# A change to a kernel

A Trainium2 kernel in raw Bass. Each change is traced through the code before it is run; then its result is given, and at the end why.

## The inputs

From the reference program:

~~~python
D_MODEL = 1024
BATCH = 1
SEQ = 256
DEPTH = 2
GRID_W = 64
CTX_LEN = 256
EPS = 1e-6
F32 = jnp.float32
SSD_HEADS = 8
SSD_HEAD_DIM = 64
SSD_INNER = SSD_HEADS * SSD_HEAD_DIM
SSD_GROUPS = 2
SSD_STATE = 128
SSD_CHUNK = 128
SSD_CONV = 3
SSD_GN = SSD_GROUPS * SSD_STATE
SSD_XB = SSD_INNER + SSD_GN
SSD_CONV_DIM = SSD_XB + SSD_GN
ATTN_HEADS = 8
ATTN_KV_HEADS = 2
ATTN_HEAD_DIM = 64
ATTN_Q_PER_KV = ATTN_HEADS // ATTN_KV_HEADS
ATTN_INNER = ATTN_HEADS * ATTN_HEAD_DIM
ATTN_KV_INNER = ATTN_KV_HEADS * ATTN_HEAD_DIM
ATTN_BLOCK = 128
ATTN_SCALE = ATTN_HEAD_DIM ** -0.5
ROPE_THETA = 10000.0
ROPE_AXIS_DIM = ATTN_HEAD_DIM // 2
HY_WIDTH = 512
HY_CONV = 3
HY_BANDS = 16
HY_EMB = 1 + 2 * HY_BANDS
HY_HIDDEN = 64
HY_FAST_DECAY_PCT = 0.3
HY_SLOW_DECAY_PCT = 1.5
HY_TARGET = 1e-2
D_MIX = SSD_INNER + ATTN_INNER + HY_WIDTH
D_FF = ((8 * D_MODEL // 3 + 255) // 256) * 256
N_MOD = 6
OFF_K = 0
OFF_V = OFF_K + ATTN_KV_INNER
OFF_XB = OFF_V + ATTN_KV_INNER
~~~

The reference program's inputs, by name, type and shape:

~~~text
x: float32 [1, 256, 1024]
c: float32 [1, 1024]
ctx: float32 [1, 256, 1024]
c_ctx: float32 [1024]
w_mod: float32 [2, 1024, 6144]
b_mod: float32 [2, 6144]
norm1_g: float32 [2, 1024]
w_in: float32 [2, 1024, 3856]
ssd_conv_w: float32 [2, 3, 1024]
ssd_conv_b: float32 [2, 1024]
ssd_a_log: float32 [2, 2, 8]
ssd_dt_bias: float32 [2, 2, 8]
ssd_d: float32 [2, 8]
ssd_norm_g: float32 [2, 512]
q_norm_g: float32 [2, 64]
k_norm_g: float32 [2, 64]
attn_norm_g: float32 [2, 512]
hy_conv_w: float32 [2, 3, 1536]
hy_conv_b: float32 [2, 1536]
hy_w1: float32 [2, 33, 64]
hy_b1: float32 [2, 64]
hy_freq: float32 [2, 64]
hy_w2: float32 [2, 64, 64]
hy_b2: float32 [2, 64]
hy_w3: float32 [2, 64, 1024]
hy_bias: float32 [2, 512]
hy_norm_g: float32 [2, 512]
w_out: float32 [2, 1536, 1024]
norm2_g: float32 [2, 1024]
w_gu: float32 [2, 1024, 5632]
w_down: float32 [2, 2816, 1024]
final_g: float32 [1024]
~~~

## The kernel

This version passes the check below. Parts that the changes do not touch are left out, as marked.

~~~python
import numpy as np
import concourse.bass as bass
from concourse import mybir
from contextlib import ExitStack
F32 = mybir.dt.float32
F32R = mybir.dt.float32r
ACT = mybir.ActivationFunctionType
ALU = mybir.AluOpType
AX_X = mybir.AxisListType.X
P = 128
D = 1024
L = 256
T = 2 * L
DEPTH = 2
KD = D // P
EPS = 1e-6
HEADS, HD = 8, 64
QKW = (HEADS + 2) * HD
GN = 256
NFREQ = 4
DFF = 2816
MODB = 6 * KD
CW = 256
OFF_K, OFF_XB, OFF_DT, OFF_C, OFF_Q, OFF_Z, OFF_HY = 0, 256, 1024, 1040, 1296, 1808, 2320
V_BMOD, V_N1, V_N2, V_SSDG, V_ATTG, V_HYG, V_SCB, V_HCB, V_FIN = 0, 48, 56, 64, 68, 72, 76, 84, 96
NA = 104
V_SCW, V_HCW, V_C, V_CC = NA, NA + 24, NA + 60, NA + 68
NB = 76
NV = NA + NB
W_IN = ([("xbc", OFF_XB + CW * i, i) for i in range(3)] + [("xbc", OFF_C, 3)]
# ... lines 31 to 33 left out
FFN = [(0, 6), (6, 5)]
STAGES = [("in", 15, 15), ("out", 8, 4), ("gu0", 12, 12), ("down0", 8, 4), ("gu1", 10, 10), ("down1", 8, 4)]
def plan():
    at, g, q = {}, 0, 0
    for l in range(DEPTH):
        for name, chunks, pairs in STAGES:
            at[l, name] = (g, q)
            g, q = g + chunks, q + pairs
    return at
PLAN = plan()
LAST_CHUNK = PLAN[DEPTH - 1, "down1"][0] + 7
HALF = 4 * CW
SMALL_LOADS = 48
CONV_CHUNKS = sum(kind in ("xbc", "hy") for kind, _, _ in W_IN)
CONV_BANK = (5, 6, 7, 0)
MODS = DEPTH * MODB // 2
MODS_BEFORE, MODS_IN = 11, 15
PV_BEFORE = (0, 8 * T // P)
def ffn_at(l, part):
    return l * sum(n for _, n in FFN) + sum(n for _, n in FFN[:part])
def constants():
# ... lines 55 to 80 left out
    row, col = np.repeat(np.arange(L // 64), 64).astype(f4), np.tile(np.arange(64), L // 64).astype(f4)
# ... lines 82 to 86 left out
def backbone(nc, x, c, ctx_in, c_ctx, w_mod, b_mod, norm1_g, w_in, ssd_conv_w, ssd_conv_b, ssd_a_log,
# ... lines 88 to 90 left out
    with ExitStack() as stack:
        base = (nc.sbuf_base + 63) // 64 * 64
        KB = 1024
        def at(name, kb, shape, dt=F32):
            return nc.alloc_sbuf_tensor_at(name, [P] + shape, dt, offset=base + int(kb * KB))
        def sem(name):
            return stack.enter_context(nc.semaphore(name))
        xT = at("xT", 0, [KD, T])
# ... lines 99 to 105 left out
        spec = at("spec", 172, [5, 512])
# ... lines 107 to 113 left out
        vecT = at("vecT", 198, [DEPTH, NV])
        modv = at("modv", 199.5, [DEPTH, MODB, 2])
        amod = at("amod", 200.25, [DEPTH, 2, KD, 2])
        qkg = at("qkg", 200.5, [DEPTH, 2, HD])
        wdt = at("wdt", 201.5, [8, 16])
        wdt_hi, wdt_lo = at("wdt_hi", 202, [8, 16], F32R), at("wdt_lo", 202.5, [8, 16], F32R)
        bc16 = at("bc16", 203, [DEPTH, 3, 16])
        cact = at("cact", 203.5, [KD, 2])
        hyc = at("hyc", 203.625, [4])
        (dtr, dab, dmx, dt, adt, cs, ncs, tot, wst, ecs, etot) = (
            at(n, 203.75 + 0.25 * i, [4, 16]) for i, n in enumerate(
                ("dtr", "dab", "dmx", "dt", "adt", "cs", "ncs", "tot", "wst", "ecs", "etot")))
        st4 = at("st4", 206.5, [4])
        sm = at("sm", 206.5625, [3, 16])
        rs40 = at("rs40", 206.8125, [4, 10])
        eps1 = at("eps1", 207, [1])
        t_w1, t_w2, t_w3 = at("t_w1", 48, [HD]), at("t_w2", 48.25, [HD]), at("t_w3", 48.5, [D])
        t_arg, t_k, t_h = at("t_arg", 52.5, [L]), at("t_k", 53.5, [L]), at("t_h", 54.5, [2, L])
        t_filt = at("t_filt", 57, [2, D])
        t_feats, t_decay = at("t_feats", 72, [L]), at("t_decay", 73, [2, 512])
        t_sum, t_diff = at("t_sum", 77, [2, 512]), at("t_diff", 81, [2, 512])
        t_hyb = at("t_hyb", 85, [512])
        sqr, hf = at("sqr", 48, [2, T]), at("hf", 52, [2, T])
        hm, rstd = at("hm", 56, [2, T]), at("rstd", 60, [T])
        lnt = at("lnt", 62, [T])
        x_nat = at("x_nat", 16, [4, D])
        stag = at("stag", 32, [DEPTH, 2, P])
        y_nat = at("y_nat", 16, [2, D])
# ... lines 142 to 164 left out
        ps = stack.enter_context(nc.psum_tensor("ps", [P, 8, 512], F32))
        MOD, STAT = 4, 5
        ident, ones, trif, trib = (c_sq[:, i, :] for i in range(4))
# ... lines 168 to 173 left out
        mod_done = sem("mod_done")
        consts_full, x_full, small_full, hyw_full = sem("consts_full"), sem("x_full"), sem("small_full"), sem("hyw_full")
        wdt_full, wdt_hi_done, wdt_split = sem("wdt_full"), sem("wdt_hi_done"), sem("wdt_split")
        out_stored = sem("out_stored")
        conv_init = sem("conv_init")
        ffn_hi, ffn_lo = sem("ffn_hi"), sem("ffn_lo")
        reached = {e: sem(f"{e}_reached") for e in ("pe", "act", "dve")}
        S = {name: sem(name) for name in (
            "x_transposed", "xT_ready", "vec_transposed", "cact_ready",
            "filt_psum", "arg_ready", "sine_ready", "taps_ready", "spectra_psum",
            "squares", "square_summed", "rstd_ready", "hm_ready", "h_hi_ready", "h_ready", "dt_psum",
            "dt_abs", "softplus_tail", "adt_ready", "cums_psum", "decays_arg", "xs_transposed", "xsn_ready",
            "bnat_ready", "g_cst_psum", "g_cst_ready", "cum_rows", "diff_ready", "decay_exp", "mt_ready",
            "y_head_done", "state_ready", "yoff_psum", "xw_ready", "state_psum", "y_gated", "y_rms", "y_normed",
            "feat_psum", "f_hi_ready",
            "head_ss", "head_rms", "heads_ready", "heads_transposed", "qkT_ready", "scores", "row_max",
# ... lines 190 to 193 left out
        class Program:
            def __init__(self, eng, me):
                self.eng, self.me = eng, me
                self.made, self.seen, self.points = {}, {}, 0
            def sig(self, ins, name):
                self.made[name] = self.made.get(name, 0) + 1
                ins.then_inc(S[name], 1)
            def after(self, name, k=1):
                self.seen[name] = self.seen.get(name, 0) + k
                self.eng.wait_ge(S[name], self.seen[name])
            def own(self, name):
                self.eng.wait_ge(S[name], self.made[name])
            def link(self, ins):
                self.sig(ins, f"{self.me}_link")
            def settle(self):
                self.own(f"{self.me}_link")
            def chain(self, ins):
                self.link(ins)
                self.settle()
            def barrier(self):
                self.points += 1
                self.eng.drain().then_inc(reached[self.me], 1)
                for e in ("pe", "act", "dve"):
                    if e != self.me:
                        self.eng.wait_ge(reached[e], self.points)
        def tokens(l):
            return T if l == 0 else L
        def tile_orders(d):
            return (2, 3, 0, 1) if d == 0 else (3, 2, 1, 0)
        def per_head(src, t, d):
            return src[:, t, 8 * d:8 * d + 8].unsqueeze(2).to_broadcast([P, 8, HD])
        def heads(ap):
            return ap.rearrange("p (h d) -> p h d", d=HD)
        block = stack.enter_context(nc.Block())
        @block.sync
        def _(sp):
            sp.dma_start(x_nat[:, 0:2, :], x[0].rearrange("(t p) d -> p t d", p=P)).then_inc(x_full, 16)
            sp.dma_start(x_nat[:, 2:4, :], ctx_in[0].rearrange("(t p) d -> p t d", p=P)).then_inc(x_full, 16)
            for dst, src in ((c_sq, k_sq), (c_fwd, k_fwd), (c_inv, k_inv), (c_rope, k_rope)):
                sp.dma_start(dst[:], src).then_inc(consts_full, 16)
            def load_mod(m, i=0):
                if m >= 2:
                    sp.wait_ge(mod_done, i * 2 + (m - 1))
                src = w_mod[m // 24].rearrange("(k p) n -> p k n", p=P)
                sp.dma_start(m_raw[:, m % 2, :].rearrange("p (k n) -> p k n", n=CW),
                             src[:, :, bass.ds(i * (2 * CW) + (m % 24) * CW, CW)]).then_inc(m_full[m % 2], 16)
            def load_w(g, src, nk, step=0):
                if g >= 2:
                    sp.wait_ge(w_lo_pool, step + (g - 1))
                    sp.wait_ge(w_lo_dve, step + (g - 1))
                sp.dma_start(w_raw[:, g % 2, 0:nk * CW].rearrange("p (k n) -> p k n", n=CW), src)\
                    .then_inc(w_full[g % 2], 16)
            def load_small(l):
                for dst, src in ((t_w1[0:33, :], hy_w1[l]), (t_w2[0:64, :], hy_w2[l]), (t_w3[0:64, :], hy_w3[l]),
                                 (hyc[0:64, 0:1], hy_b1[l].rearrange("(p o) -> p o", o=1)),
                                 (hyc[0:64, 1:2], hy_freq[l].rearrange("(p o) -> p o", o=1)),
                                 (hyc[0:64, 2:3], hy_b2[l].rearrange("(p o) -> p o", o=1)),
                                 (t_hyb[0:1, :], hy_bias[l].rearrange("(o n) -> o n", o=1)),
                                 (t_feats[0:33, :], k_feats), (t_decay[:], k_decay)):
                    sp.dma_start(dst, src).then_inc(hyw_full, 16)
                sp.dma_start(wdt[:], w_in[l].rearrange("(k p) n -> p k n", p=P)[:, :, OFF_DT:OFF_DT + 16])\
                    .then_inc(wdt_full, 16)
            def load_in(l, j):
                load_w(PLAN[l, "in"][0] + j, w_in[l].rearrange("(k p) n -> p k n", p=P)[:, :, W_IN[j][1]:W_IN[j][1] + CW], 8)
            for l in range(DEPTH):
                if l == 1:
                    load_in(1, 0)
                    load_in(1, 1)
                    for e in ("pe", "act", "dve"):
                        sp.wait_ge(reached[e], 8)
                load_small(l)
                if l == 0:
                    load_in(0, 0)
                    load_in(0, 1)
                    for m in range(MODS_BEFORE + 1):
                        load_mod(m)
                for j in range(2, len(W_IN)):
# ... lines 271 to 280 left out
                for part, (c0, n) in enumerate(FFN):
# ... lines 282 to 291 left out
                    with sp.Fori(0, 2) as i:
                        for j in range(4):
                            k0 = 2 * c0 + n * (j % 2)
                            load_w(g + j, src[:, k0:k0 + n, bass.ds(i * (2 * CW) + (j // 2) * CW, CW)], n, i * 4)
            sp.wait_ge(S["y_nat_ready"], 1)
            sp.dma_start(out[0].rearrange("(t p) d -> p t d", p=P), y_nat[:]).then_inc(out_stored, 16)
            sp.wait_ge(out_stored, 16)
        @block.gpsimd
        def _(pool):
            def split(g, step=0):
                pool.wait_ge(w_hi_done, step * 2 + (2 * g + 1))
                nc.gpsimd.tensor_tensor(w_lo[:, g % 2, 0:HALF], w_raw[:, g % 2, 0:HALF],
                                        w_hi[:, g % 2, 0:HALF].bitcast(F32), ALU.subtract).then_inc(w_lo_pool, 1)
            for l in range(DEPTH):
                pool.wait_ge(wdt_full, 16 * (l + 1))
                nc.gpsimd.tensor_copy(wdt_hi[:], wdt[:]).then_inc(wdt_hi_done, 1)
                pool.wait_ge(wdt_hi_done, l + 1)
                nc.gpsimd.tensor_tensor(wdt_lo[:], wdt[:], wdt_hi[:].bitcast(F32), ALU.subtract).then_inc(wdt_split, 1)
                g = PLAN[l, "in"][0]
                for j in range(len(W_IN)):
# ... lines 312 to 318 left out
        def _(pe):
# ... lines 320 to 322 left out
            def mod_step(m, step, i=0):
                j, k = step // KD, step % KD
                if step == 0:
                    pe.wait_ge(m_full[m % 2], i * 16 + 16 * (m // 2 + 1))
                last = mm(ps[:, MOD, bass.ds(i * 8 + (4 * m + 2 * j), 2)], m_raw[:, m % 2, k * CW + j * P:k * CW + (j + 1) * P],
                          cact[:, k, :], start=(k == 0), stop=(k == KD - 1))
                if step == 2 * KD - 1:
                    last.then_inc(mod_done, 1)
            def mods(first, chunks):
                for m in range(first, first + chunks):
                    for step in range(2 * KD):
                        mod_step(m, step)
            def product(g, q, first, final, nk, k0, n, hi, lo, step=0, half=0, token_tiles=None, mod=None):
                pe.wait_ge(w_lo_pool, step + (g + 1))
                pe.wait_ge(w_lo_dve, step + (g + 1))
                if first and q >= 2:
                    pe.wait_ge(pair_free[q % 2], half + q // 2)
                b, s = 2 * (q % 2), g % 2
                if token_tiles is None:
# ... lines 342 to 364 left out
            def project(l, stage, nk, n):
                g0, q0 = PLAN[l, stage]
                with pe.Fori(0, 2) as i:
                    for j in range(4):
                        product(g0 + j, q0 + j // 2, j % 2 == 0, j % 2 == 1, nk, nk * (j % 2), n, f_hi, f_lo,
                                step=i * 4, half=i)
            def stats(n):
                for k in range(KD):
                    p.after("squares")
                    p.sig(mm(ps[:, STAT, 0:n], ones, sqr[:, k % 2, 0:n], start=(k == 0), stop=(k == KD - 1)), "square_summed")
            def to_features(nat, tiles):
                for f in range(4):
                    for t in range(tiles):
                        last = transpose(ps[:, f, t * P:(t + 1) * P], nat[:, t, f * P:(f + 1) * P], ident)
                    p.sig(last, "feat_psum")
            pe.wait_ge(consts_full, 64)
            pe.wait_ge(x_full, 32)
            for k in range(KD):
                if k >= 4:
                    p.after("xT_ready")
                for t in range(4):
                    last = transpose(ps[:, k % 4, t * P:(t + 1) * P], x_nat[:, t, k * P:(k + 1) * P], ident)
                p.sig(last, "x_transposed")
            pe.wait_ge(small_full, 16 * SMALL_LOADS)
            for l in range(DEPTH):
                transpose(ps[:, 6, l * NV:l * NV + NA], stag[0:NA, l, 0, :], ident[0:NA, 0:NA])
                last = transpose(ps[:, 6, l * NV + NA:(l + 1) * NV], stag[0:NB, l, 1, :], ident[0:NB, 0:NB])
            p.sig(last, "vec_transposed")
            p.after("cact_ready")
            for l in range(DEPTH):
                n = tokens(l)
                tiles = n // P
                p.barrier()
                pe.wait_ge(hyw_full, 16 * 9 * (l + 1))
                p.sig(mm(ps[0:64, 6, 0:L], t_w1[0:33, :], t_feats[0:33, :], start=True, stop=True), "filt_psum")
                if l == 0:
                    mods(0, 2)
                p.after("sine_ready")
                p.sig(mm(ps[0:64, 7, 0:L], t_w2[0:64, :], t_h[0:64, 0, :], start=True, stop=True), "filt_psum")
                if l == 0:
                    mods(2, 2)
                p.after("sine_ready")
                for t in range(2):
                    for j in range(2):
                        last = mm(ps[:, 2 * t + j, :], t_h[0:64, 1, t * P:(t + 1) * P], t_w3[0:64, j * 512:(j + 1) * 512],
                                  start=True, stop=True)
                p.sig(last, "filt_psum")
                if l == 0:
                    mods(4, 4)
                p.after("taps_ready")
                for b, col, src in ((0, 0, t_sum), (1, P, t_sum), (2, 4 * P, t_diff), (3, 3 * P, t_diff), (6, 5 * P, t_sum)):
                    for t in range(2):
                        last = mm(ps[:, b, :], c_fwd[:, t, col:col + P], src[:, t, :], start=(t == 0), stop=(t == 1))
                p.sig(last, "spectra_psum")
                p.barrier()
                stats(T)
                pe.wait_ge(wdt_split, l + 1)
                for t in range(4):
                    for k in range(KD):
                        if t == 0:
                            if l == 0 and k < MODS_BEFORE - 8:
                                mods(8 + k, 1)
                            p.after("h_ready")
                        tok, o = slice(t * P, (t + 1) * P), ps[:, 6, t * 16:(t + 1) * 16]
# ... lines 429 to 561 left out
                for part, (c0, cnt) in enumerate(FFN):
# ... lines 563 to 567 left out
                    m += 2 * cnt
                    pe.wait_ge(ffn_lo, ffn_at(l, part) + cnt)
                    project(l, f"down{part}", cnt, n)
                p.barrier()
# ... lines 572 to 576 left out
                p.sig(last, "y_fin_psum")
        @block.scalar
        def _(act):
            A = nc.scalar.activation
            p = Program(act, "act")
            loads = []
            for l in range(DEPTH):
                for row, v, cnt in ((V_BMOD, b_mod[l], 48), (V_N1, norm1_g[l], 8), (V_N2, norm2_g[l], 8),
                                    (V_SSDG, ssd_norm_g[l], 4), (V_ATTG, attn_norm_g[l], 4), (V_HYG, hy_norm_g[l], 4),
                                    (V_SCB, ssd_conv_b[l], 8), (V_HCB, hy_conv_b[l], 12), (V_FIN, final_g, 8)):
                    loads.append((stag[row:row + cnt, l, 0, :], v.rearrange("(j p) -> j p", p=P)))
                for row, v, cnt in ((V_SCW, ssd_conv_w[l], 24), (V_HCW, hy_conv_w[l], 36)):
                    for w in range(3):
                        loads.append((stag[row - NA + w * cnt // 3:row - NA + (w + 1) * cnt // 3, l, 1, :],
                                      v[w].rearrange("(j p) -> j p", p=P)))
                for row, v in ((V_C, c[0]), (V_CC, c_ctx)):
                    loads.append((stag[row - NA:row - NA + 8, l, 1, :], v.rearrange("(j p) -> j p", p=P)))
                for dst, v, cnt in ((bc16[:, l, 0, 0:8], ssd_dt_bias[l, 0], 8), (bc16[:, l, 0, 8:16], ssd_dt_bias[l, 1], 8),
                                    (bc16[:, l, 1, 0:8], ssd_a_log[l, 0], 8), (bc16[:, l, 1, 8:16], ssd_a_log[l, 1], 8),
                                    (bc16[:, l, 2, 0:8], ssd_d[l], 8), (qkg[:, l, 0, :], q_norm_g[l], HD),
                                    (qkg[:, l, 1, :], k_norm_g[l], HD)):
                    loads.append((dst, v.rearrange("(o h) -> o h", o=1).to_broadcast([P, cnt])))
            assert len(loads) == SMALL_LOADS, len(loads)
            for dst, src in loads:
                act.dma_start(dst, src).then_inc(small_full, 16)
            def norm(n, src):
                for k in range(KD):
                    if k >= 2:
                        p.after("square_summed")
                    p.sig(A(sqr[:, k % 2, 0:n], src[:, k, 0:n], ACT.Square), "squares")
                p.after("square_summed", 2)
                p.chain(A(lnt[:, 0:n], ps[:, STAT, 0:n], ACT.Ln, scale=1.0 / D, bias=eps1[:, 0:1]))
                p.sig(A(rstd[:, 0:n], lnt[:, 0:n], ACT.Exp, scale=-0.5), "rstd_ready")
            def round_h(n):
                for k in range(KD):
                    p.after("hm_ready")
                    p.sig(A(h_hi[:, k, 0:n], hm[:, k % 2, 0:n], ACT.Copy), "h_hi_ready")
            def round_features(l, blk0, gcol, n):
                for f in range(4):
                    p.after("feat_psum")
                    p.sig(A(f_hi[:, blk0 + f, 0:n], ps[:, f, 0:n], ACT.Identity, scale=vecT[:, l, gcol + f:gcol + f + 1]), "f_hi_ready")
            def token_rms(nat, scratch, tiles, name):
                for t in range(tiles):
                    p.chain(A(scratch, nat[:, t, :], ACT.Square, accum_out=st4[:, t:t + 1]))
                p.chain(A(st4[:, 0:tiles], st4[:, 0:tiles], ACT.Ln, scale=1.0 / 512, bias=eps1[:, 0:1]))
                p.sig(A(st4[:, 0:tiles], st4[:, 0:tiles], ACT.Exp, scale=-0.5), name)
            def round_w(g, step=0, half=0):
                act.wait_ge(w_full[g % 2], half * 16 + 16 * (g // 2 + 1))
                if g >= 2:
                    act.wait_ge(w_used, step + (g - 1))
                for a in (0, HALF):
                    A(w_hi[:, g % 2, a:a + HALF], w_raw[:, g % 2, a:a + HALF], ACT.Copy).then_inc(w_hi_done, 1)
            for k in range(KD):
                p.after("x_transposed")
                p.sig(A(xT[:, k, :], ps[:, k % 4, :], ACT.Copy), "xT_ready")
            p.after("vec_transposed")
            p.link(A(vecT[:].rearrange("p l v -> p (l v)"), ps[:, 6, 0:DEPTH * NV], ACT.Copy))
            act.wait_ge(small_full, 16 * SMALL_LOADS)
            for l in range(DEPTH):
                p.link(A(bc16[:, l, 1, :], bc16[:, l, 1, :], ACT.Exp))
            p.settle()
            A(cact[:, :, 0], vecT[:, 0, V_C:V_C + 8], ACT.Silu)
            p.sig(A(cact[:, :, 1], vecT[:, 0, V_CC:V_CC + 8], ACT.Silu), "cact_ready")
            for l in range(DEPTH):
                n = tokens(l)
                tiles = n // P
                p.barrier()
                for i in range(2):
                    p.after("arg_ready")
                    p.sig(A(t_h[0:64, i, :], t_arg[0:64, :], ACT.Sin), "sine_ready")
                p.barrier()
                if l == 0:
                    round_w(0)
                    round_w(1)
                norm(T, xT)
                round_h(T)
                g0, q0 = PLAN[l, "in"]
                waiting = None
                for j, (kind, col, idx) in enumerate(W_IN):
                    g, q = g0 + j, q0 + j
                    b = 2 * (q % 2)
                    round_w(g + 2)
                    if kind in ("xbc", "hy"):
                        act.wait_ge(w_used, g + 1)
                        for jj in range(2):
                            blk = 2 * idx + jj
# ... lines 663 to 669 left out
                            A(dst, ps[:, b + jj, 0:wide], ACT.Identity, scale=vecT[:, l, wc:wc + 1],
                              bias=vecT[:, l, bc:bc + 1]).then_inc(conv_init, 1)
                    if waiting is not None:
                        wq, wi, ww = waiting
                        act.wait_ge(pair_free[wq % 2], wq // 2 + 1)
                        p.link(A(xbc[:, 2 * wi:2 * wi + 2, 0:ww], xbc[:, 2 * wi:2 * wi + 2, 0:ww], ACT.Silu))
                    waiting = (q, idx, T if idx < 3 else n) if kind == "xbc" else None
                    if kind == "z":
                        act.wait_ge(w_used, g + 1)
                        for bb in range(tiles // 2):
                            last = A(zs[:, 2 * bb:2 * bb + 2, idx * CW:(idx + 1) * CW],
# ... lines 681 to 742 left out
                def round_stage(stage):
                    g0 = PLAN[l, stage][0]
                    last = l == DEPTH - 1 and stage == "down1"
                    with act.Fori(0, 1 if last else 2) as i:
                        for j in range(4):
                            round_w(g0 + j + 2, i * 4, i * 2)
                    if last:
                        for j in range(4, 6):
                            round_w(g0 + j + 2)
# ... lines 752 to 755 left out
                for part, (c0, cnt) in enumerate(FFN):
                    g0, q0 = PLAN[l, f"gu{part}"]
                    bg = 2 * (q0 % 2)
                    with act.Fori(0, cnt) as i:
                        round_w(g0 + 2, i * 2, i)
                        A(gate[:, :, 0:n], ps[:, bg:bg + 2, 0:n], ACT.Silu).then_inc(pair_free[q0 % 2], 1)
                        round_w(g0 + 3, i * 2, i)
                        act.wait_ge(pair_free[(q0 + 1) % 2], i + ((q0 + 1) // 2 + 1))
                        A(f_hi[:, bass.ds(i * 2, 2), 0:n], hidden[:, :, 0:n], ACT.Copy).then_inc(ffn_hi, 1)
                    round_stage(f"down{part}")
                p.barrier()
            norm(L, xT)
        @block.vector
        def _(dve):
            V = nc.vector
            TT, TS, STT = V.tensor_tensor, V.tensor_scalar, V.scalar_tensor_tensor
            p = Program(dve, "dve")
            def modulated(l, which, n):
                p.after("rstd_ready")
                def rest(k):
                    p.after("h_hi_ready")
                    p.sig(TT(h_lo[:, k, 0:n], hm[:, k % 2, 0:n], h_hi[:, k, 0:n].bitcast(F32), ALU.subtract), "h_ready")
                for k in range(KD):
                    if k >= 2:
                        rest(k - 2)
                        p.own("h_ready")
                    p.chain(TT(hf[:, k % 2, 0:n], xT[:, k, 0:n], rstd[:, 0:n], ALU.mult))
                    for s in range(n // L):
                        ins = TS(hm[:, k % 2, s * L:(s + 1) * L], hf[:, k % 2, s * L:(s + 1) * L],
                                 amod[:, l, which, k, s:s + 1], modv[:, l, 24 * which + k, s:s + 1], ALU.mult, ALU.add)
                    p.sig(ins, "hm_ready")
                rest(KD - 2)
                rest(KD - 1)
            def split_w(g, step=0):
                dve.wait_ge(w_hi_done, step * 2 + (2 * g + 2))
                TT(w_lo[:, g % 2, HALF:2 * HALF], w_raw[:, g % 2, HALF:2 * HALF],
                   w_hi[:, g % 2, HALF:2 * HALF].bitcast(F32), ALU.subtract).then_inc(w_lo_dve, 1)
            def split_features(l, blk0, gcol, n):
                for f in range(4):
                    p.after("feat_psum")
                    p.after("f_hi_ready")
                    STT(out=f_lo[:, blk0 + f, 0:n], in0=ps[:, f, 0:n], scalar=vecT[:, l, gcol + f:gcol + f + 1],
                        in1=f_hi[:, blk0 + f, 0:n].bitcast(F32), op0=ALU.mult, op1=ALU.subtract)
            def read_mod(l, b0, b1):
                o = l * 2 * MODB
                src = ps[:, MOD, o:o + 2 * MODB].rearrange("p (b s) -> p b s", s=2)
                for s in range(2):
                    p.link(TT(modv[:, l, b0:b1, s], src[:, b0:b1, s], vecT[:, l, V_BMOD + b0:V_BMOD + b1], ALU.add))
                p.settle()
            def scale_mod(l, which):
                for s in range(2):
                    p.link(STT(out=amod[:, l, which, :, s], in0=modv[:, l, 24 * which + 8:24 * which + 16, s], scalar=1.0,
                               in1=vecT[:, l, V_N1 + 8 * which:V_N1 + 8 * which + 8], op0=ALU.add, op1=ALU.mult))
                p.settle()
            def residual(l, stage, gate_blk, n):
                g0, q0 = PLAN[l, stage]
                def two_pairs(i, splits):
                    for pr in range(2):
                        q = q0 + pr
                        b = 2 * (q % 2)
                        if splits > 2 * pr:
                            split_w(g0 + 2 * pr + 2, i * 4)
                        dve.wait_ge(w_used, i * 4 + (g0 + 2 * pr + 2))
                        for jj in range(2):
                            blk = 2 * pr + jj
                            for s in range(n // L):
                                res = xT[:, bass.ds(i * 4 + blk, 1), s * L:(s + 1) * L].rearrange("p o n -> p (o n)")
                                ins = STT(out=res, in0=ps[:, b + jj, s * L:(s + 1) * L],
                                          scalar=modv[:, l, bass.ds(i * 4 + (blk + gate_blk), 1), s:s + 1].rearrange("p o s -> p (o s)"),
                                          in1=res, op0=ALU.mult, op1=ALU.add)
                        ins.then_inc(pair_free[q % 2], 1)
                        if splits > 2 * pr:
                            split_w(g0 + 2 * pr + 3, i * 4)
                last = g0 + 7 == LAST_CHUNK
                with dve.Fori(0, 1 if last else 2) as i:
                    two_pairs(i, 4)
                if last:
                    two_pairs(1, 2)
            V.memset(eps1[:, 0:1], EPS)
            p.after("cact_ready")
            for l in range(DEPTH):
                p.link(TS(bc16[:, l, 1, :], bc16[:, l, 1, :], -1.0, None, ALU.mult))
                p.link(TS(qkg[:, l, 0, :], qkg[:, l, 0, :], HD ** -0.5, None, ALU.mult))
            p.settle()
            for l in range(DEPTH):
                n = tokens(l)
                tiles = n // P
                p.barrier()
                for i in range(2):
                    p.after("filt_psum")
                    p.chain(TS(t_arg[0:64, :], ps[0:64, 6 + i, 0:L], hyc[0:64, 2 * i:2 * i + 1], hyc[0:64, 1:2], ALU.add, ALU.mult))
                    p.chain(TS(t_k[0:64, :], t_arg[0:64, :], 0.15915494309189535, 12582912.0, ALU.mult, ALU.add))
                    p.chain(TS(t_k[0:64, :], t_k[0:64, :], 12582912.0, None, ALU.subtract))
                    for part in (6.28125, 1.9350051879882812e-03, 3.0199159819567e-07):
                        p.chain(STT(out=t_arg[0:64, :], in0=t_k[0:64, :], scalar=-part, in1=t_arg[0:64, :], op0=ALU.mult, op1=ALU.add))
                    p.sig(TS(t_arg[0:64, :], t_arg[0:64, :], 3.1415925, -3.1415925, ALU.min, ALU.max), "arg_ready")
                p.after("filt_psum")
                for t in range(2):
                    for j in range(2):
                        p.link(TT(t_filt[:, t, j * 512:(j + 1) * 512], ps[:, 2 * t + j, :], t_decay[:, t, :], ALU.mult))
                p.settle()
                p.chain(V.memset(t_filt[0:1, 0, 512:1024], 0.0))
                p.link(TT(t_sum[:], t_filt[:, :, 0:512], t_filt[:, :, 512:1024], ALU.add))
                p.link(TT(t_diff[:], t_filt[:, :, 0:512], t_filt[:, :, 512:1024], ALU.subtract))
                p.settle()
                p.sig(TT(t_sum[0:1, 0, :], t_sum[0:1, 0, :], t_hyb[0:1, :], ALU.add), "taps_ready")
                p.after("spectra_psum")
                V.tensor_copy(spec[:, 0:4, :], ps[:, 0:4, :])
                V.tensor_copy(spec[:, 4, :], ps[:, 6, :])
                if l == 0:
                    dve.wait_ge(mod_done, 8)
                    read_mod(0, 0, 16)
                    scale_mod(0, 0)
                else:
                    dve.wait_ge(mod_done, MODS)
                    read_mod(1, 0, MODB)
                    scale_mod(1, 0)
                    scale_mod(1, 1)
                p.barrier()
                if l == 0:
                    split_w(0)
                    split_w(1)
                modulated(l, 0, T)
                p.after("dt_psum")
                p.link(TT(dtr[:], ps[:, 6, 0:64].rearrange("p (t i) -> p t i", i=16),
                          bc16[:, l, 0:1, :].to_broadcast([P, 4, 16]), ALU.add))
                g0, q0 = PLAN[l, "in"]
                blocks = l * 2 * CONV_CHUNKS
                for j, (kind, col, idx) in enumerate(W_IN):
# ... lines 885 to 887 left out
                    if kind in ("xbc", "hy"):
# ... lines 889 to 896 left out
                        for d3, p3, w0, w2 in cols:
                            blocks += 1
                            dve.wait_ge(conv_init, blocks)
                            p.link(STT(out=d3[:, :, 1:L], in0=p3[:, :, 0:L - 1], scalar=vecT[:, l, w0:w0 + 1],
                                       in1=d3[:, :, 1:L], op0=ALU.mult, op1=ALU.add))
# ... lines 902 to 906 left out
                        if kind == "hy" and 2 <= idx < 4:
                            dve.wait_ge(pair_free[q % 2], q // 2 + 1)
                            s = slice(2 * (idx - 2), 2 * (idx - 2) + 2)
                            TT(hyv[:, s, 0:n], hyv[:, s, 0:n], x1[:, s, 0:n], ALU.mult)
                    elif kind in ("kv", "q"):
                        dve.wait_ge(w_used, g + 1)
                        for bb in range(2 if kind == "kv" else tiles // 2):
                            src = ps[:, b + bb, :].rearrange("p (t n) -> p t n", t=2)
# ... lines 915 to 1134 left out
_INS = ["x", "c", "ctx", "c_ctx", "w_mod", "b_mod", "norm1_g", "w_in", "ssd_conv_w", "ssd_conv_b", "ssd_a_log",
# ... lines 1136 to 1138 left out
_CONSTS = ["sq", "fwd", "inv", "feats", "decay", "rope"]
def kernel(**inputs):
# ... lines 1141 to 1145 left out
    for name, a in [(n, inputs[n]) for n in _INS] + [(f"const_{n}", tables[n].astype(np.float32)) for n in _CONSTS]:
        a = np.ascontiguousarray(a)
        arrays[f"in_{name}_dram"] = a
        args.append(nc.dram_tensor(f"in_{name}_dram", a.shape, mybir.dt.from_np(a.dtype), kind="ExternalInput").ap())
    args.append(nc.dram_tensor("out_0_dram", (1, L, D), F32, kind="ExternalOutput").ap())
# ... lines 1151 to 1154 left out
~~~

## The check

Each version is built for the chip and then run in the instruction-level simulator with its race detector on. The run must end, and the outputs must be finite and agree with the reference within bounds. A version can fail by a data race, a semaphore race, a deadlock, NaN or inf, wrong values, a read of memory that it has not written, or a refusal by the build. The simulator fills memory that was never written with NaN and refuses most reads of bytes that still belong to an earlier tile.

## Change 1, to the kernel above

~~~diff
--- before.py
+++ after.py
@@ -43,7 +43,7 @@
 PLAN = plan()
 LAST_CHUNK = PLAN[DEPTH - 1, "down1"][0] + 7
 HALF = 4 * CW
-SMALL_LOADS = 48
+SMALL_LOADS = 18
 CONV_CHUNKS = sum(kind in ("xbc", "hy") for kind, _, _ in W_IN)
 CONV_BANK = (5, 6, 7, 0)
 MODS = DEPTH * MODB // 2
@@ -127,12 +127,11 @@
         sm = at("sm", 206.5625, [3, 16])
         rs40 = at("rs40", 206.8125, [4, 10])
         eps1 = at("eps1", 207, [1])
-        t_w1, t_w2, t_w3 = at("t_w1", 48, [HD]), at("t_w2", 48.25, [HD]), at("t_w3", 48.5, [D])
-        t_arg, t_k, t_h = at("t_arg", 52.5, [L]), at("t_k", 53.5, [L]), at("t_h", 54.5, [2, L])
-        t_filt = at("t_filt", 57, [2, D])
-        t_feats, t_decay = at("t_feats", 72, [L]), at("t_decay", 73, [2, 512])
-        t_sum, t_diff = at("t_sum", 77, [2, 512]), at("t_diff", 81, [2, 512])
-        t_hyb = at("t_hyb", 85, [512])
+        t_w3, t_decay, t_hyb = at("t_w3", 168, [D]), at("t_decay", 172, [2, 512]), at("t_hyb", 176, [512])
+        t_w1, t_w2, t_feats = at("t_w1", 182, [HD]), at("t_w2", 182.25, [HD]), at("t_feats", 182.5, [L])
+        t_arg, t_k, t_h = at("t_arg", 64, [L]), at("t_k", 65, [L]), at("t_h", 66, [2, L])
+        t_filt = at("t_filt", 68, [2, D])
+        t_sum, t_diff = at("t_sum", 76, [2, 512]), at("t_diff", 80, [2, 512])
         sqr, hf = at("sqr", 48, [2, T]), at("hf", 52, [2, T])
         hm, rstd = at("hm", 56, [2, T]), at("rstd", 60, [T])
         lnt = at("lnt", 62, [T])
@@ -180,7 +179,7 @@
         reached = {e: sem(f"{e}_reached") for e in ("pe", "act", "dve")}
         S = {name: sem(name) for name in (
             "x_transposed", "xT_ready", "vec_transposed", "cact_ready",
-            "filt_psum", "arg_ready", "sine_ready", "taps_ready", "spectra_psum",
+            "filt_psum", "spec_ready", "arg_ready", "sine_ready", "taps_ready", "spectra_psum",
             "squares", "square_summed", "rstd_ready", "hm_ready", "h_hi_ready", "h_ready", "dt_psum",
             "dt_abs", "softplus_tail", "adt_ready", "cums_psum", "decays_arg", "xs_transposed", "xsn_ready",
             "bnat_ready", "g_cst_psum", "g_cst_ready", "cum_rows", "diff_ready", "decay_exp", "mt_ready",
@@ -257,11 +256,12 @@
                 load_w(PLAN[l, "in"][0] + j, w_in[l].rearrange("(k p) n -> p k n", p=P)[:, :, W_IN[j][1]:W_IN[j][1] + CW], 8)
             for l in range(DEPTH):
                 if l == 1:
+                    for e in ("pe", "act", "dve"):
+                        sp.wait_ge(reached[e], 4)
+                load_small(l)
+                if l == 1:
                     load_in(1, 0)
                     load_in(1, 1)
-                    for e in ("pe", "act", "dve"):
-                        sp.wait_ge(reached[e], 8)
-                load_small(l)
                 if l == 0:
                     load_in(0, 0)
                     load_in(0, 1)
@@ -385,24 +385,22 @@
                 for t in range(4):
                     last = transpose(ps[:, k % 4, t * P:(t + 1) * P], x_nat[:, t, k * P:(k + 1) * P], ident)
                 p.sig(last, "x_transposed")
-            pe.wait_ge(small_full, 16 * SMALL_LOADS)
-            for l in range(DEPTH):
-                transpose(ps[:, 6, l * NV:l * NV + NA], stag[0:NA, l, 0, :], ident[0:NA, 0:NA])
-                last = transpose(ps[:, 6, l * NV + NA:(l + 1) * NV], stag[0:NB, l, 1, :], ident[0:NB, 0:NB])
-            p.sig(last, "vec_transposed")
-            p.after("cact_ready")
             for l in range(DEPTH):
                 n = tokens(l)
                 tiles = n // P
-                p.barrier()
                 pe.wait_ge(hyw_full, 16 * 9 * (l + 1))
                 p.sig(mm(ps[0:64, 6, 0:L], t_w1[0:33, :], t_feats[0:33, :], start=True, stop=True), "filt_psum")
-                if l == 0:
-                    mods(0, 2)
+                stats(T)
                 p.after("sine_ready")
                 p.sig(mm(ps[0:64, 7, 0:L], t_w2[0:64, :], t_h[0:64, 0, :], start=True, stop=True), "filt_psum")
                 if l == 0:
-                    mods(2, 2)
+                    pe.wait_ge(small_full, 16 * SMALL_LOADS)
+                    for i in range(DEPTH):
+                        transpose(ps[:, 6, i * NV:i * NV + NA], stag[0:NA, i, 0, :], ident[0:NA, 0:NA])
+                        last = transpose(ps[:, 6, i * NV + NA:(i + 1) * NV], stag[0:NB, i, 1, :], ident[0:NB, 0:NB])
+                    p.sig(last, "vec_transposed")
+                    p.after("cact_ready")
+                    mods(0, 4)
                 p.after("sine_ready")
                 for t in range(2):
                     for j in range(2):
@@ -416,9 +414,8 @@
                     for t in range(2):
                         last = mm(ps[:, b, :], c_fwd[:, t, col:col + P], src[:, t, :], start=(t == 0), stop=(t == 1))
                 p.sig(last, "spectra_psum")
-                p.barrier()
-                stats(T)
                 pe.wait_ge(wdt_split, l + 1)
+                p.after("spec_ready")
                 for t in range(4):
                     for k in range(KD):
                         if t == 0:
@@ -580,22 +577,19 @@
             A = nc.scalar.activation
             p = Program(act, "act")
             loads = []
-            for l in range(DEPTH):
-                for row, v, cnt in ((V_BMOD, b_mod[l], 48), (V_N1, norm1_g[l], 8), (V_N2, norm2_g[l], 8),
-                                    (V_SSDG, ssd_norm_g[l], 4), (V_ATTG, attn_norm_g[l], 4), (V_HYG, hy_norm_g[l], 4),
-                                    (V_SCB, ssd_conv_b[l], 8), (V_HCB, hy_conv_b[l], 12), (V_FIN, final_g, 8)):
-                    loads.append((stag[row:row + cnt, l, 0, :], v.rearrange("(j p) -> j p", p=P)))
-                for row, v, cnt in ((V_SCW, ssd_conv_w[l], 24), (V_HCW, hy_conv_w[l], 36)):
-                    for w in range(3):
-                        loads.append((stag[row - NA + w * cnt // 3:row - NA + (w + 1) * cnt // 3, l, 1, :],
-                                      v[w].rearrange("(j p) -> j p", p=P)))
-                for row, v in ((V_C, c[0]), (V_CC, c_ctx)):
-                    loads.append((stag[row - NA:row - NA + 8, l, 1, :], v.rearrange("(j p) -> j p", p=P)))
-                for dst, v, cnt in ((bc16[:, l, 0, 0:8], ssd_dt_bias[l, 0], 8), (bc16[:, l, 0, 8:16], ssd_dt_bias[l, 1], 8),
-                                    (bc16[:, l, 1, 0:8], ssd_a_log[l, 0], 8), (bc16[:, l, 1, 8:16], ssd_a_log[l, 1], 8),
-                                    (bc16[:, l, 2, 0:8], ssd_d[l], 8), (qkg[:, l, 0, :], q_norm_g[l], HD),
-                                    (qkg[:, l, 1, :], k_norm_g[l], HD)):
-                    loads.append((dst, v.rearrange("(o h) -> o h", o=1).to_broadcast([P, cnt])))
+            for row, v, cnt in ((V_BMOD, b_mod, 48), (V_N1, norm1_g, 8), (V_N2, norm2_g, 8), (V_SSDG, ssd_norm_g, 4),
+                                (V_ATTG, attn_norm_g, 4), (V_HYG, hy_norm_g, 4), (V_SCB, ssd_conv_b, 8),
+                                (V_HCB, hy_conv_b, 12)):
+                loads.append((stag[row:row + cnt, :, 0, :], v.rearrange("l (j p) -> j l p", p=P)))
+            for row, v, cnt in ((V_SCW, ssd_conv_w, 24), (V_HCW, hy_conv_w, 36)):
+                loads.append((stag[row - NA:row - NA + cnt, :, 1, :], v.rearrange("l w (j p) -> (w j) l p", p=P)))
+            for row, v, half in ((V_FIN, final_g, 0), (V_C - NA, c[0], 1), (V_CC - NA, c_ctx, 1)):
+                loads.append((stag[row:row + 8, :, half, :],
+                              v.rearrange("(j o p) -> j o p", o=1, p=P).to_broadcast([8, DEPTH, P])))
+            for dst, v, cnt in ((bc16[:, :, 0, :], ssd_dt_bias.rearrange("l d h -> l (d h)"), 16),
+                                (bc16[:, :, 1, :], ssd_a_log.rearrange("l d h -> l (d h)"), 16),
+                                (bc16[:, :, 2, 0:8], ssd_d, 8), (qkg[:, :, 0, :], q_norm_g, HD), (qkg[:, :, 1, :], k_norm_g, HD)):
+                loads.append((dst, v.rearrange("(o l) h -> o l h", o=1).to_broadcast([P, DEPTH, cnt])))
             assert len(loads) == SMALL_LOADS, len(loads)
             for dst, src in loads:
                 act.dma_start(dst, src).then_inc(small_full, 16)
@@ -607,10 +601,13 @@
                 p.after("square_summed", 2)
                 p.chain(A(lnt[:, 0:n], ps[:, STAT, 0:n], ACT.Ln, scale=1.0 / D, bias=eps1[:, 0:1]))
                 p.sig(A(rstd[:, 0:n], lnt[:, 0:n], ACT.Exp, scale=-0.5), "rstd_ready")
-            def round_h(n):
-                for k in range(KD):
+            def round_h(n, k0=0, k1=KD):
+                for k in range(k0, k1):
                     p.after("hm_ready")
                     p.sig(A(h_hi[:, k, 0:n], hm[:, k % 2, 0:n], ACT.Copy), "h_hi_ready")
+            def sine(i):
+                p.after("arg_ready")
+                p.sig(A(t_h[0:64, i, :], t_arg[0:64, :], ACT.Sin), "sine_ready")
             def round_features(l, blk0, gcol, n):
                 for f in range(4):
                     p.after("feat_psum")
@@ -629,27 +626,27 @@
             for k in range(KD):
                 p.after("x_transposed")
                 p.sig(A(xT[:, k, :], ps[:, k % 4, :], ACT.Copy), "xT_ready")
-            p.after("vec_transposed")
-            p.link(A(vecT[:].rearrange("p l v -> p (l v)"), ps[:, 6, 0:DEPTH * NV], ACT.Copy))
-            act.wait_ge(small_full, 16 * SMALL_LOADS)
-            for l in range(DEPTH):
-                p.link(A(bc16[:, l, 1, :], bc16[:, l, 1, :], ACT.Exp))
-            p.settle()
-            A(cact[:, :, 0], vecT[:, 0, V_C:V_C + 8], ACT.Silu)
-            p.sig(A(cact[:, :, 1], vecT[:, 0, V_CC:V_CC + 8], ACT.Silu), "cact_ready")
             for l in range(DEPTH):
                 n = tokens(l)
                 tiles = n // P
-                p.barrier()
-                for i in range(2):
-                    p.after("arg_ready")
-                    p.sig(A(t_h[0:64, i, :], t_arg[0:64, :], ACT.Sin), "sine_ready")
-                p.barrier()
+                norm(T, xT)
+                sine(0)
                 if l == 0:
+                    p.after("vec_transposed")
+                    p.link(A(vecT[:].rearrange("p l v -> p (l v)"), ps[:, 6, 0:DEPTH * NV], ACT.Copy))
+                    act.wait_ge(small_full, 16 * SMALL_LOADS)
+                    p.link(A(bc16[:, :, 1, :], bc16[:, :, 1, :], ACT.Exp))
+                    p.settle()
+                    A(cact[:, :, 0], vecT[:, 0, V_C:V_C + 8], ACT.Silu)
+                    p.sig(A(cact[:, :, 1], vecT[:, 0, V_CC:V_CC + 8], ACT.Silu), "cact_ready")
+                    sine(1)
                     round_w(0)
                     round_w(1)
-                norm(T, xT)
-                round_h(T)
+                    round_h(T)
+                else:
+                    round_h(T, 0, 2)
+                    sine(1)
+                    round_h(T, 2)
                 g0, q0 = PLAN[l, "in"]
                 waiting = None
                 for j, (kind, col, idx) in enumerate(W_IN):
@@ -770,12 +767,13 @@
             V = nc.vector
             TT, TS, STT = V.tensor_tensor, V.tensor_scalar, V.scalar_tensor_tensor
             p = Program(dve, "dve")
-            def modulated(l, which, n):
-                p.after("rstd_ready")
+            def modulated(l, which, n, k0=0, k1=KD):
+                if k0 == 0:
+                    p.after("rstd_ready")
                 def rest(k):
                     p.after("h_hi_ready")
                     p.sig(TT(h_lo[:, k, 0:n], hm[:, k % 2, 0:n], h_hi[:, k, 0:n].bitcast(F32), ALU.subtract), "h_ready")
-                for k in range(KD):
+                for k in range(k0, k1):
                     if k >= 2:
                         rest(k - 2)
                         p.own("h_ready")
@@ -784,8 +782,9 @@
                         ins = TS(hm[:, k % 2, s * L:(s + 1) * L], hf[:, k % 2, s * L:(s + 1) * L],
                                  amod[:, l, which, k, s:s + 1], modv[:, l, 24 * which + k, s:s + 1], ALU.mult, ALU.add)
                     p.sig(ins, "hm_ready")
-                rest(KD - 2)
-                rest(KD - 1)
+                if k1 == KD:
+                    rest(KD - 2)
+                    rest(KD - 1)
             def split_w(g, step=0):
                 dve.wait_ge(w_hi_done, step * 2 + (2 * g + 2))
                 TT(w_lo[:, g % 2, HALF:2 * HALF], w_raw[:, g % 2, HALF:2 * HALF],
@@ -832,23 +831,39 @@
                 if last:
                     two_pairs(1, 2)
             V.memset(eps1[:, 0:1], EPS)
-            p.after("cact_ready")
-            for l in range(DEPTH):
-                p.link(TS(bc16[:, l, 1, :], bc16[:, l, 1, :], -1.0, None, ALU.mult))
-                p.link(TS(qkg[:, l, 0, :], qkg[:, l, 0, :], HD ** -0.5, None, ALU.mult))
-            p.settle()
+            def argument(i):
+                p.after("filt_psum")
+                if i == 1:
+                    p.after("sine_ready")
+                p.chain(TS(t_arg[0:64, :], ps[0:64, 6 + i, 0:L], hyc[0:64, 2 * i:2 * i + 1], hyc[0:64, 1:2], ALU.add, ALU.mult))
+                p.chain(TS(t_k[0:64, :], t_arg[0:64, :], 0.15915494309189535, 12582912.0, ALU.mult, ALU.add))
+                p.chain(TS(t_k[0:64, :], t_k[0:64, :], 12582912.0, None, ALU.subtract))
+                for part in (6.28125, 1.9350051879882812e-03, 3.0199159819567e-07):
+                    p.chain(STT(out=t_arg[0:64, :], in0=t_k[0:64, :], scalar=-part, in1=t_arg[0:64, :], op0=ALU.mult, op1=ALU.add))
+                p.sig(TS(t_arg[0:64, :], t_arg[0:64, :], 3.1415925, -3.1415925, ALU.min, ALU.max), "arg_ready")
             for l in range(DEPTH):
                 n = tokens(l)
                 tiles = n // P
-                p.barrier()
-                for i in range(2):
-                    p.after("filt_psum")
-                    p.chain(TS(t_arg[0:64, :], ps[0:64, 6 + i, 0:L], hyc[0:64, 2 * i:2 * i + 1], hyc[0:64, 1:2], ALU.add, ALU.mult))
-                    p.chain(TS(t_k[0:64, :], t_arg[0:64, :], 0.15915494309189535, 12582912.0, ALU.mult, ALU.add))
-                    p.chain(TS(t_k[0:64, :], t_k[0:64, :], 12582912.0, None, ALU.subtract))
-                    for part in (6.28125, 1.9350051879882812e-03, 3.0199159819567e-07):
-                        p.chain(STT(out=t_arg[0:64, :], in0=t_k[0:64, :], scalar=-part, in1=t_arg[0:64, :], op0=ALU.mult, op1=ALU.add))
-                    p.sig(TS(t_arg[0:64, :], t_arg[0:64, :], 3.1415925, -3.1415925, ALU.min, ALU.max), "arg_ready")
+                argument(0)
+                if l == 0:
+                    argument(1)
+                    p.after("cact_ready")
+                    p.link(TS(bc16[:, :, 1, :], bc16[:, :, 1, :], -1.0, None, ALU.mult))
+                    p.link(TS(qkg[:, :, 0, :], qkg[:, :, 0, :], HD ** -0.5, None, ALU.mult))
+                    p.settle()
+                    dve.wait_ge(mod_done, 8)
+                    read_mod(0, 0, 16)
+                    scale_mod(0, 0)
+                    split_w(0)
+                    split_w(1)
+                    modulated(0, 0, T, 0, 2)
+                else:
+                    dve.wait_ge(mod_done, MODS)
+                    read_mod(1, 0, MODB)
+                    scale_mod(1, 0)
+                    scale_mod(1, 1)
+                    modulated(1, 0, T, 0, 2)
+                    argument(1)
                 p.after("filt_psum")
                 for t in range(2):
                     for j in range(2):
@@ -859,23 +874,12 @@
                 p.link(TT(t_diff[:], t_filt[:, :, 0:512], t_filt[:, :, 512:1024], ALU.subtract))
                 p.settle()
                 p.sig(TT(t_sum[0:1, 0, :], t_sum[0:1, 0, :], t_hyb[0:1, :], ALU.add), "taps_ready")
+                p.own("taps_ready")
+                modulated(l, 0, T, 2, 6)
                 p.after("spectra_psum")
                 V.tensor_copy(spec[:, 0:4, :], ps[:, 0:4, :])
-                V.tensor_copy(spec[:, 4, :], ps[:, 6, :])
-                if l == 0:
-                    dve.wait_ge(mod_done, 8)
-                    read_mod(0, 0, 16)
-                    scale_mod(0, 0)
-                else:
-                    dve.wait_ge(mod_done, MODS)
-                    read_mod(1, 0, MODB)
-                    scale_mod(1, 0)
-                    scale_mod(1, 1)
-                p.barrier()
-                if l == 0:
-                    split_w(0)
-                    split_w(1)
-                modulated(l, 0, T)
+                p.sig(V.tensor_copy(spec[:, 4, :], ps[:, 6, :]), "spec_ready")
+                modulated(l, 0, T, 6)
                 p.after("dt_psum")
                 p.link(TT(dtr[:], ps[:, 6, 0:64].rearrange("p (t i) -> p t i", i=16),
                           bc16[:, l, 0:1, :].to_broadcast([P, 4, 16]), ALU.add))
~~~

### Trace

1. The hunks in order:
 - `SMALL_LOADS` goes 48 to 18, which sets the threshold on `small_full`.
 - The filter scratch moves. `t_w3`, `t_decay` and `t_hyb` go to 168–178 KB, the small weights to 182 KB, and `t_arg` through `t_diff` to 64–84 KB.
 - New semaphore `spec_ready`.
 - SP for layer 1: `load_small` goes ahead of `load_in`, and the wait on `reached` becomes 4.
 - PE: both barriers at the head of each layer go. `stats(T)` (bank 5) moves after the first filter matmul (bank 6). The vector transposes (bank 6) move behind the first `sine_ready`, and a `spec_ready` wait is added.
 - ACT loads are merged across layers.
 - ACT: `round_h` takes a range, `sine` is new, both head barriers go, and `norm(T, xT)` is first in the layer.
 - DVE: `modulated` takes a range. `argument` is new, both head barriers go, and `read_mod`, `split_w` and `modulated` move up.

2. Load count. Eight vectors, two convolution weights, three broadcasts and five per-head or head-dim rows make 8 + 2 + 3 + 5 = 18, so the assert holds. For `V_SCW`, the source `l w (j p) -> (w j) l p` has j stride 128 and w stride 8 × 128, so the pair merges to one stride. Destination rows run w-major, as the old `row - NA + w * cnt // 3` did. Partitions stay in dim 0. Closed.

3. Scratch overlap. `spec` covers 172 KB plus 5 × 512 × 4 = 10 KB, up to 182 KB. `t_decay` (172–176) and `t_hyb` (176–178) lie inside it. Does DVE write `spec` before these are read? The `t_decay` reads are closed by `p.settle()` and the `t_hyb` read by `p.own("taps_ready")`, both before `p.after("spectra_psum")`. Closed for layer 0. What occupies 64–84 KB, and what barrier 4 covers in layer 1, rests on left-out lines.

4. Deadlock check, layer 0. PE issues `filt_psum` 1, then `stats`. ACT runs `norm` and then `sine(0)`, waiting for `arg_ready` 1, which DVE's `argument(0)` gives after `filt_psum` 1. PE takes `sine_ready` 1, issues `filt_psum` 2, transposes, signals `vec_transposed` and waits for `cact_ready`. ACT produces that without DVE. DVE's `argument(1)` has `filt_psum` 2 and `sine_ready` 1, so `arg_ready` 2 comes, and then `sine(1)`. PE then has `sine_ready` 2, issues the third filter product and runs `mods(4, 4)`, bringing `mod_done` to 8. DVE passes `wait_ge(mod_done, 8)`. `split_w(0)` needs `w_hi_done` 2 from `round_w(0)`, which follows `sine(1)`. `modulated(0, 0, T, 0, 2)` emits two `hm_ready`; `round_h` answers them; `rest(0)` and `rest(1)` follow in the next range. No cycle appears.

5. Bank 6. Filter matmul 1 writes `ps[0:64, 6, 0:L]` and DVE reads it in `argument(0)`. The vector transposes write the bank after `sine_ready` 1, itself behind `arg_ready` 1. The ACT copy to `vecT` is settled before `cact_ready`, and the spectra matmul comes after that wait. The dt matmuls wait on `spec_ready`, signalled by the DVE copy that reads bank 6. This ordering holds.

6. Removed barriers. The waits that went with them: before, the first head barrier ordered every engine's prologue before `norm`, through `self.eng.drain().then_inc(reached[self.me], 1)` and waits on the other two engines. What prologue writes are read by the moved `norm`? Two: `eps1`, written by DVE, and `xT`, written by ACT itself.

7. `eps1`. The writer is `V.memset(eps1[:, 0:1], EPS)` on DVE, with no increment. The reader is now early on ACT: `A(lnt[:, 0:n], ps[:, STAT, 0:n], ACT.Ln, scale=1.0 / D, bias=eps1[:, 0:1])`. Which waits stand on ACT before that read in layer 0?
 - `x_transposed`, 1 to 8, from PE.
 - `square_summed`, 1 to 8, from PE.
 
 Could PE carry DVE's order across? Before the last `square_summed`, PE waits on `consts_full`, `x_full`, `xT_ready`, `hyw_full` and `squares`. The first, second and fourth are increments of SP's DMAs; the other two come from ACT. SP's `load_small(0)` has no DVE wait. DVE's first published event after the memset is the `dve_link` of `argument(0)`, waited on only by DVE, then `arg_ready` 1, which ACT takes in `sine(0)`, after the Ln. So no path runs from the memset to the Ln.

8. Could the memset be ordered by time? It is DVE's first instruction, and the Ln comes after eight transposes and eight squares, so on most schedules the value would be written. That is timing only. The Trainium skill's architecture page says the engines run in parallel and synchronise only through semaphores, so the pair remains unordered whichever runs first.

9. `xT`. ACT writes `xT[:, k, :]` with `xT_ready`, and the Squares now read it on the same engine with no own wait. For k = 0 to 3, PE's `p.after("xT_ready")` before transposes 4 to 7, and ACT's later `x_transposed` waits, close the order. For k = 4 to 7 no one waits for `xT_ready` 5 to 8 before the Square. The Square of k = 7 waits only for `square_summed` 6, which follows `squares` 6. Does the engine's in-order queue supply the order? The Trainium skill measures same-engine reads after writes as unsafe without a semaphore on the Vector engine, a ScalarE accumulator output used as the next `scale` being the same case. Here several instructions intervene and FIFO completion could cover it, so this is the weaker of the two.

10. Remaining places. `qkg` and `bc16` on DVE are read after `cact_ready`, which ACT sends after its `small_full` wait. `amod` and `modv` are settled by `scale_mod`. `rstd` is taken by `p.after("rstd_ready")` at `k0 == 0`. `t_arg` in `argument(1)` is rewritten only after `p.after("sine_ready")`. In layer 0, DVE takes `sine_ready` once; in layer 1 its second take asks for 2, although layer 0 already reached 2 through `sine(1)`. So layer 1's `argument(1)` wait can pass on layer 0's second increment, before layer 1's `sine(0)` has read `t_arg`. In between, though, DVE waits `filt_psum` 5, issued by PE after layer 1's `sine_ready` 3. That supplies the order.

11. Weighing. The unordered `eps1` write and read exists on every schedule and is met first, at the first `norm`. The `xT` read is a second possible race just before it. No wrong value need follow for a race detector to report the pair. The forecast is a data race on `eps1`.

Verdict before the run: it fails with a data race (chance of passing: 5 in 100).

### Result

The version failed with a data race.

~~~text
RaceCondition: Single-core race (core 0)
READ(eps1_92) without proper synchronization with prior op WRITE(eps1_92) which is DVE instruction #1, but this READ is only synchronized with DVE instructions through #0.
Prior Instruction I-7528 : DVE Memset out=[dt.float32@eps1_92_set:[[1, 128], [1, 1]]] mode=Const constant=897988541 
Current Instruction I-6366 : ACT Activation wait:S[square_summed]>=8 out=[dt.float32@lnt_109_set:[[512, 128], [1, 512]]] in=[dt.float32@ps_set+2560:[[4096, 128], [1, 512]], dt.float32@eps1_92_set:[[1, 128], [1, 1]], 0.0009765625, 0] func=ActivationFunctionType.Ln  update:S[act_link]++1
~~~

## Trying a fix

Step 7 found it: the WRITE is `V.memset(eps1[:, 0:1], EPS)`, DVE instruction #1, the READ is ACT's Ln. Its `square_summed` >= 8 carries DVE only through #0. The memset needs an increment that ACT awaits; step 9's unwaited `xT` gets an own wait.

~~~diff
--- before.py
+++ after.py
@@ -180,5 +180,5 @@
         S = {name: sem(name) for name in (
             "x_transposed", "xT_ready", "vec_transposed", "cact_ready",
-            "filt_psum", "spec_ready", "arg_ready", "sine_ready", "taps_ready", "spectra_psum",
+            "filt_psum", "spec_ready", "eps_ready", "arg_ready", "sine_ready", "taps_ready", "spectra_psum",
             "squares", "square_summed", "rstd_ready", "hm_ready", "h_hi_ready", "h_ready", "dt_psum",
             "dt_abs", "softplus_tail", "adt_ready", "cums_psum", "decays_arg", "xs_transposed", "xsn_ready",
@@ -627,4 +627,6 @@
                 p.after("x_transposed")
                 p.sig(A(xT[:, k, :], ps[:, k % 4, :], ACT.Copy), "xT_ready")
+            p.own("xT_ready")
+            p.after("eps_ready")
             for l in range(DEPTH):
                 n = tokens(l)
@@ -831,5 +833,5 @@
                 if last:
                     two_pairs(1, 2)
-            V.memset(eps1[:, 0:1], EPS)
+            p.sig(V.memset(eps1[:, 0:1], EPS), "eps_ready")
             def argument(i):
                 p.after("filt_psum")
~~~

The memset's completion increments `eps_ready` once, and ACT waits for 1 before the first `norm`, so every later use of `eps1` on ACT follows it. The memset waits on nothing, so no cycle arises. `xT_ready` reaches 8 from copies already issued, so the own wait ends. One semaphore is added. The remaining risk is a second fault in the reuse of 64 to 84 KB or in the wait for `reached` 4, which rest on left-out lines. Chance of passing: 82 in 100.

The patched version passed the check.

The run confirms the order of `eps1`; the patched version was not run on a chip. It cures that fault and adds `p.own("xT_ready")`, which no run tested alone and which makes the first Square wait for the last `xT` copy. The failing run had passed all eight Squares without a report on `xT`. The forecast's doubt over 64 to 84 KB and `reached` 4 was a guess at left-out lines.

## Why change 1 failed

The architecture page of the Trainium skill gives the rule: engines synchronise only through semaphores. Before the change, DVE's drain inside the first head `p.barrier()`, with ACT's wait on `reached`, ordered the pair. ACT's `arg_ready` waits also stood before `norm`; the change moves `norm` ahead of the first of them.

On a chip the pair is equally unordered, and an early Ln would take a stale bias. The memset waits for nothing, while the Ln follows DMA loads and PE work, so a wrong value there is improbable. Not run.

The trace in hindsight. Step 7 decided it, by tracing the waits before the Ln and finding none that leads back to DVE.

Step 8 is false in "eight transposes": the loop issues four per `k`, 32 in all, with eight signals.

The `xT` doubt of steps 9 and 11 did not show in the failing run. The patched version adds `p.own("xT_ready")` all the same; the check had not asked for it, since the Squares of the failing run passed without that wait.

Step 10 rightly closed layer 1's wait on 2 through `filt_psum` 5 and `sine_ready` 3. The third increment comes from ACT like the two that were counted, so it is ordered after them. The patched version leaves that wait as it was.

Step 3 left the 64–84 KB region and the coverage of `reached` 4 to left-out lines. The patched version leaves both as they are and passed.

To carry over. When a change removes a barrier or moves a consumer earlier, list each value that the consumer reads and another engine writes, constants written once included, and find the wait that now orders the read after the write.
